# Feed-forward down projection: weight sums prepared one product at a time, prefetch paced by slot count, vector-side engines in program order

A Trainium2 kernel in Tile, reviewed for correctness before it was run.

## The reference

~~~python
import math
import jax, jax.numpy as jnp
from jax import lax
import numpy as np
D_MODEL = 1024
BATCH = 1
SEQ = 512
DEPTH = 2
CHUNK = 64
Q_BLOCK = 128
N_MIXERS = 2
MEM_LEN = 256
MEM_WIDTH = D_MODEL // 4
MEM_HEADS = 4
MEM_HEAD_DIM = MEM_WIDTH // MEM_HEADS
TOKEN_WIDTH = D_MODEL - MEM_WIDTH
MIX_WIDTH = TOKEN_WIDTH + MEM_WIDTH
DIFF_HEAD_DIM = 64
DIFF_HEADS = TOKEN_WIDTH // (2 * DIFF_HEAD_DIM)
DIFF_PROJ = 3 * TOKEN_WIDTH + MEM_WIDTH
GLA_HEADS = 4
GLA_V_DIM = TOKEN_WIDTH // GLA_HEADS
GLA_K_DIM = GLA_V_DIM // 2
GLA_GATE_RANK = 16
GLA_GATE_TAU = 16.0
GLA_PROJ = 2 * GLA_HEADS * GLA_K_DIM + 2 * TOKEN_WIDTH + GLA_GATE_RANK + MEM_WIDTH
REL_BUCKETS = 32
REL_MAX_DIST = 128
D_FF = ((8 * D_MODEL // 3 + 127) // 128) * 128
CONV_WIDTH = 3
EPS = 1e-6
N_DIFF_LAYERS = (DEPTH + N_MIXERS - 1) // N_MIXERS
N_GLA_LAYERS = DEPTH // N_MIXERS
kernel_name = 'hybrid_diffattn_gla_memxattn_convffn'
def rms_norm(x, g):
    xf = x.astype(jnp.float32)
    y = xf * lax.rsqrt(jnp.mean(xf * xf, axis=-1, keepdims=True) + EPS)
    return (y * g.astype(jnp.float32)).astype(x.dtype)
def t5_bucket(rel):
    half = REL_BUCKETS // 2
    max_exact = half // 2
    ret = jnp.where(rel > 0, half, 0)
    n = jnp.abs(rel)
    nf = jnp.maximum(n, 1).astype(jnp.float32)
    large = max_exact + (jnp.log(nf / max_exact) / math.log(REL_MAX_DIST / max_exact)
                         * (half - max_exact)).astype(jnp.int32)
    large = jnp.minimum(large, half - 1)
    return ret + jnp.where(n < max_exact, n, large)
def diff_attention(q, k, v, qk_norm_g, lam_vecs, out_norm_g, rel_bias, lam_init):
    B, S = q.shape[0], q.shape[1]
    H, d = DIFF_HEADS, DIFF_HEAD_DIM
    nb = S // Q_BLOCK
    q = rms_norm(q, qk_norm_g[0]) * (d ** -0.5)
    k = rms_norm(k, qk_norm_g[1])
    q = q.transpose(0, 2, 3, 1, 4)
    k = k.transpose(0, 2, 3, 1, 4)
    v = v.transpose(0, 2, 1, 3)
    lv = lam_vecs.astype(jnp.float32)
    lam = jnp.exp(jnp.sum(lv[0] * lv[1])) - jnp.exp(jnp.sum(lv[2] * lv[3])) + lam_init
    table = rel_bias.astype(jnp.float32)
    key_pos = jnp.arange(S)
    key_chunk = key_pos // CHUNK
    q_blocks = jnp.moveaxis(q.reshape(B, H, 2, nb, Q_BLOCK, d), 3, 0)
    def attend_block(args):
        qb, b_idx = args
        q_pos = b_idx * Q_BLOCK + jnp.arange(Q_BLOCK)
        logits = jnp.einsum('bhmqd,bhmkd->bhmqk', qb, k).astype(jnp.float32)
        bias = table[t5_bucket(key_pos[None, :] - q_pos[:, None])]
        logits = logits + jnp.transpose(bias, (2, 0, 1))[None, :, None]
        visible = key_chunk[None, :] <= (q_pos // CHUNK)[:, None]
        logits = jnp.where(visible, logits, -jnp.inf)
        p = jax.nn.softmax(logits, axis=-1)
        w = p[:, :, 0] - lam * p[:, :, 1]
        return jnp.einsum('bhqk,bhkv->bhqv', w.astype(v.dtype), v)
    o = lax.map(attend_block, (q_blocks, jnp.arange(nb)))
    o = o.transpose(1, 0, 3, 2, 4).reshape(B, S, H, 2 * d)
    o = rms_norm(o, out_norm_g) * (1.0 - lam_init)
    return o.reshape(B, S, H * 2 * d)
def gla_attention(q, k, v, r, gate_low, gate_w, gate_b, out_norm_g):
    B, S = q.shape[0], q.shape[1]
    H, dk, dv = GLA_HEADS, GLA_K_DIM, GLA_V_DIM
    nc = S // CHUNK
    f32 = jnp.float32
    log_a = jax.nn.log_sigmoid((gate_low @ gate_w + gate_b).astype(f32)) / GLA_GATE_TAU
    def to_chunks(t, dim):
        return t.astype(f32).reshape(B, nc, CHUNK, H, dim).transpose(0, 3, 1, 2, 4)
    qc = to_chunks(q, dk) * (dk ** -0.5)
    kc = to_chunks(k, dk)
    vc = to_chunks(v, dv)
    g = jnp.cumsum(to_chunks(log_a, dk), axis=3)
    g_end = g[:, :, :, -1:, :]
    eg, ieg = jnp.exp(g), jnp.exp(-g)
    a_past = jnp.einsum('bhnqd,bhnkd->bhnqk', qc * eg, kc * ieg)
    a_future = jnp.einsum('bhnqd,bhnkd->bhnqk', qc * ieg, kc * eg)
    t_idx = jnp.arange(CHUNK)
    scores = jnp.where(t_idx[None, :] <= t_idx[:, None], a_past, a_future)
    intra = jnp.einsum('bhnqk,bhnkv->bhnqv', scores, vc)
    kv = jnp.einsum('bhnkd,bhnkv->bhndv', kc * jnp.exp(g_end - g), vc)
    decay = jnp.exp(g_end[:, :, :, 0, :])
    def step(state, inp):
        kv_n, dec_n = inp
        return dec_n[..., None] * state + kv_n, state
    _, s_prev = lax.scan(step, jnp.zeros((B, H, dk, dv), f32),
                         (jnp.moveaxis(kv, 2, 0), jnp.moveaxis(decay, 2, 0)))
    inter = jnp.einsum('bhnqd,nbhdv->bhnqv', qc * eg, s_prev)
    o = (intra + inter).transpose(0, 2, 3, 1, 4).reshape(B, S, H, dv)
    o = rms_norm(o, out_norm_g).reshape(B, S, H * dv)
    return (o * jax.nn.silu(r.astype(f32))).astype(r.dtype)
def memory_cross_attention(q, mem, mem_norm_g, w_kv, qk_norm_g):
    B, S = q.shape[0], q.shape[1]
    M = mem.shape[1]
    q = q.reshape(B, S, MEM_HEADS, MEM_HEAD_DIM)
    kv = rms_norm(mem, mem_norm_g) @ w_kv
    k, v = jnp.split(kv, 2, axis=-1)
    k = k.reshape(B, M, MEM_HEADS, MEM_HEAD_DIM)
    v = v.reshape(B, M, MEM_HEADS, MEM_HEAD_DIM)
    q = rms_norm(q, qk_norm_g[0]) * (MEM_HEAD_DIM ** -0.5)
    k = rms_norm(k, qk_norm_g[1])
    logits = jnp.einsum('bqhd,bkhd->bhqk', q, k).astype(jnp.float32)
    p = jax.nn.softmax(logits, axis=-1)
    o = jnp.einsum('bhqk,bkhd->bqhd', p.astype(v.dtype), v)
    return o.reshape(B, S, MEM_WIDTH)
def conv_ffn(h, w_up, conv_w, conv_b, w_down):
    u = h @ w_up
    c = lax.conv_general_dilated(u, conv_w[:, None, :].astype(u.dtype), window_strides=(1,),
                                 padding=[(CONV_WIDTH - 1, 0)],
                                 dimension_numbers=('NWC', 'WIO', 'NWC'),
                                 feature_group_count=u.shape[-1]) + conv_b
    a, g = jnp.split(c, 2, axis=-1)
    return (jax.nn.silu(g) * a) @ w_down
def setup_inputs(seed: int = 0) -> dict:
    key = jax.random.key(seed)
    ks = jax.random.split(key, 21)
    f32 = jnp.float32
    def nrm(k, shape, scale):
        return jax.random.normal(k, shape, f32) * scale
    def gain(k, shape):
        return 1.0 + 0.05 * jax.random.normal(k, shape, f32)
    return {
        'x': nrm(ks[0], (BATCH, SEQ, D_MODEL), 1.0),
        'mem': nrm(ks[1], (BATCH, MEM_LEN, D_MODEL), 1.0),
        'rel_bias': nrm(ks[2], (REL_BUCKETS, DIFF_HEADS), 0.5),
        'attn_norm': gain(ks[3], (DEPTH, D_MODEL)),
        'ffn_norm': gain(ks[4], (DEPTH, D_MODEL)),
        'mem_norm': gain(ks[5], (DEPTH, D_MODEL)),
        'w_in_diff': nrm(ks[6], (N_DIFF_LAYERS, D_MODEL, DIFF_PROJ), D_MODEL ** -0.5),
        'diff_qk_norm': gain(ks[7], (N_DIFF_LAYERS, 2, DIFF_HEAD_DIM)),
        'diff_lambda': nrm(ks[8], (N_DIFF_LAYERS, 4, DIFF_HEAD_DIM), 0.1),
        'diff_out_norm': gain(ks[9], (N_DIFF_LAYERS, 2 * DIFF_HEAD_DIM)),
        'w_in_gla': nrm(ks[10], (N_GLA_LAYERS, D_MODEL, GLA_PROJ), D_MODEL ** -0.5),
        'gla_gate_w': nrm(ks[11], (N_GLA_LAYERS, GLA_GATE_RANK, GLA_HEADS * GLA_K_DIM), GLA_GATE_RANK ** -0.5),
        'gla_gate_b': nrm(ks[12], (N_GLA_LAYERS, GLA_HEADS * GLA_K_DIM), 0.1),
        'gla_out_norm': gain(ks[13], (N_GLA_LAYERS, GLA_V_DIM)),
        'w_mem_kv': nrm(ks[14], (DEPTH, D_MODEL, 2 * MEM_WIDTH), D_MODEL ** -0.5),
        'mem_qk_norm': gain(ks[15], (DEPTH, 2, MEM_HEAD_DIM)),
        'w_out': nrm(ks[16], (DEPTH, MIX_WIDTH, D_MODEL), MIX_WIDTH ** -0.5),
        'w_up': nrm(ks[17], (DEPTH, D_MODEL, 2 * D_FF), D_MODEL ** -0.5),
        'conv_w': nrm(ks[18], (DEPTH, CONV_WIDTH, 2 * D_FF), CONV_WIDTH ** -0.5),
        'conv_b': nrm(ks[19], (DEPTH, 2 * D_FF), 0.02),
        'w_down': nrm(ks[20], (DEPTH, D_FF, D_MODEL), D_FF ** -0.5),
    }
def reference(x, mem, rel_bias, attn_norm, ffn_norm, mem_norm, w_in_diff, diff_qk_norm,
              diff_lambda, diff_out_norm, w_in_gla, gla_gate_w, gla_gate_b, gla_out_norm,
              w_mem_kv, mem_qk_norm, w_out, w_up, conv_w, conv_b, w_down):
    B, S = x.shape[0], x.shape[1]
    tw = TOKEN_WIDTH
    for i in range(DEPTH):
        h = rms_norm(x, attn_norm[i])
        j = i // N_MIXERS
        if i % N_MIXERS == 0:
            proj = h @ w_in_diff[j]
            q = proj[..., :tw].reshape(B, S, DIFF_HEADS, 2, DIFF_HEAD_DIM)
            k = proj[..., tw:2 * tw].reshape(B, S, DIFF_HEADS, 2, DIFF_HEAD_DIM)
            v = proj[..., 2 * tw:3 * tw].reshape(B, S, DIFF_HEADS, 2 * DIFF_HEAD_DIM)
            mem_q = proj[..., 3 * tw:]
            lam_init = 0.8 - 0.6 * math.exp(-0.3 * i)
            mix = diff_attention(q, k, v, diff_qk_norm[j], diff_lambda[j], diff_out_norm[j],
                                 rel_bias, lam_init)
        else:
            proj = h @ w_in_gla[j]
            kw = GLA_HEADS * GLA_K_DIM
            q = proj[..., :kw]
            k = proj[..., kw:2 * kw]
            v = proj[..., 2 * kw:2 * kw + tw]
            r = proj[..., 2 * kw + tw:2 * kw + 2 * tw]
            gate_low = proj[..., 2 * kw + 2 * tw:2 * kw + 2 * tw + GLA_GATE_RANK]
            mem_q = proj[..., 2 * kw + 2 * tw + GLA_GATE_RANK:]
            mix = gla_attention(q, k, v, r, gate_low, gla_gate_w[j], gla_gate_b[j], gla_out_norm[j])
        cross = memory_cross_attention(mem_q, mem, mem_norm[i], w_mem_kv[i], mem_qk_norm[i])
        x = x + jnp.concatenate([mix.astype(x.dtype), cross.astype(x.dtype)], axis=-1) @ w_out[i]
        h = rms_norm(x, ffn_norm[i])
        x = x + conv_ffn(h, w_up[i], conv_w[i], conv_b[i], w_down[i])
    return x
_drawn_inputs = setup_inputs
def setup_inputs(seed=0):
    import zlib
    import numpy as np
    out = dict(_drawn_inputs(seed))
    spreads = {}
    factors = {'mem_norm': 8.0,
     'gla_gate_b': 3.493,
     'gla_out_norm': 12.316,
     'mem_qk_norm': 8.0,
     'conv_b': 2.956}
    for name, (base, spread) in spreads.items():
        noise = np.random.default_rng([zlib.crc32(name.encode()), seed]).standard_normal(out[name].shape)
        drawn = base * np.exp(spread * noise) if base else spread * noise
        out[name] = __import__('jax').numpy.asarray(drawn.astype(out[name].dtype))
    for name, factor in factors.items():
        out[name] = (out[name] * factor).astype(out[name].dtype)
    return out
~~~

## The kernel before

This version passed the check below.

Parts that the change does not touch are left out, as marked.

~~~python
import math
from bisect import bisect
from collections import deque
from contextlib import ExitStack
from itertools import cycle
import concourse.bass as bass
import concourse.tile as tile
from concourse import mybir
from concourse._compat import with_exitstack
F32 = mybir.dt.float32
F32R = mybir.dt.float32r
I32 = mybir.dt.int32
AF = mybir.ActivationFunctionType
ALU = mybir.AluOpType
AX = mybir.AxisListType
PSUM = bass.MemoryType.PSUM
DRAM = bass.MemoryType.DRAM
D = 1024
S = 512
KT = D // 128
NB = S // 128
MEM = 256
DFF = 2816
NJ = 2 * DFF // 128
EPS = 1e-6
LAM_INIT = 0.8 - 0.6 * math.exp(-0.3 * 0)
WTILE = 1024
GROUPS = (3, 4, 4)
XS = 36
WB = 5
RAWS = 6
STEPS, FILL = (8, 14, 20, 26), (3.2, 2.5, 1.2, 0.8, 1.3)
K8 = tuple(range(KT))
C4 = tuple(range(4))
PASS = ([[(c, (0, 1, 2)) for c in C4], [(c, (3, 6, 7, 4, 5)) for c in C4]],
        [[(c, (0, 1, 2, 6, 7)) for c in (0, 1, 2)] + [(3, (0, 1, 2))],
         [(c, (3, 4, 5)) for c in (0, 1, 2)] + [(3, (6, 7, 3, 4, 5))]])
def _ffn():
    steps, q = [], 0
    for i, nq in enumerate(GROUPS):
        steps += [("up", t) for t in range(2 * q + (i > 0), 2 * (q + nq) + (i + 1 < len(GROUPS)))]
        steps.append(("down", i))
        q += nq
    return steps
def _pieces():
    plan = []
    def piece(key, name, i, ks, *ranges):
        plan.append((key, name, i, ks, ranges))
    for l in range(2):
        if l == 0:
            w = "w_in_diff"
            piece(("qk", 0), w, 0, K8, (0, 256), (768, 1024))
            piece(("vm", 0), w, 0, K8, (1536, 1792), (2304, 2560))
            piece(("qk", 1), w, 0, K8, (256, 512), (1024, 1280))
            piece(("kv", 0), "w_mem_kv", 0, K8, (0, 512))
            piece(("v", 1), w, 0, K8, (1792, 2304))
            piece(("qk", 2), w, 0, K8, (512, 768), (1280, 1536))
            piece(("kv", 1), "w_mem_kv", 1, K8, (0, 512))
        else:
            w = "w_in_gla"
            piece(("gm", 1), w, 0, K8, (2304, 2576))
            for c in range(5):
                piece(("g", c), w, 0, K8, (512 * c, min(512 * c + 512, 2304)))
        for i, part in enumerate(PASS[l]):
            for c, ks in part:
                piece(("o", l, i, c), "w_out", l, ks, (256 * c, 256 * c + 256))
        base = 0
        for what, i in _ffn():
            if what == "up":
                for h in range(2):
                    f = DFF * h + 128 * i
                    piece(("u", l, i, h), "w_up", l, K8, (f, f + 128))
            else:
                for c in range(2):
                    piece(("dn", l, i, c), "w_down", l, GROUPS[i], (512 * c, 512 * c + 512))
    return plan
def _blocks():
    out = []
    for key, name, i, ks, ranges in _pieces():
        w = sum(b - a for a, b in ranges)
        if key[0] == "dn":
            base, (f, _) = sum(GROUPS[:key[2]]), ranges[0]
            ks = [tuple(2 * q + j for q in range(base, base + ks)) for j in range(2)]
            out.append([(name, i, ks[j], ((f + 256 * h, f + 256 * h + 256),), 256)
                        for h, j in ((0, 0), (1, 0), (1, 1), (0, 1))])
            continue
        step = WTILE // w
        out.append([(name, i, ks[j:j + step], ranges, w) for j in range(0, len(ks), step)])
    return out
class Filler:
    def __init__(self):
        self.q = deque()
        self.credit = 0.0
    def add(self, cost, fn):
        self.q.append((cost, fn))
    def mark(self, name):
        self.q.append((0.0, name))
    def _pop(self):
        cost, fn = self.q.popleft()
        if isinstance(fn, str):
            return fn
        fn()
        self.credit -= cost
        return None
    def fill(self, us):
        self.credit = min(self.credit, 0.0) + us
        while self.q and (self.credit > 0 or isinstance(self.q[0][1], str)):
            self._pop()
    def need(self, name):
        if any(fn == name for _, fn in self.q):
            credit = self.credit
            while self._pop() != name:
                pass
            self.credit = credit
    def flush(self):
        while self.q:
            self._pop()
        self.credit = 0.0
@with_exitstack
def trunk(ctx, tc, head_d, x_t, mem_t, wpack, cols_a_d, cols_d, conv_d, gate_d, rel_bias, diff_lambda, consts, onehot, out):
    nc = tc.nc
    mm = nc.tensor.matmul
    V, A, G = nc.vector, nc.scalar, nc.gpsimd
    perm = ctx.enter_context(tc.tile_pool(name="perm", bufs=1))
    xs = ctx.enter_context(tc.tile_pool(name="xs", bufs=1))
    wp = ctx.enter_context(tc.tile_pool(name="wp", bufs=2))
    cp = ctx.enter_context(tc.tile_pool(name="cp", bufs=4))
    ps = ctx.enter_context(tc.tile_pool(name="ps", bufs=2, space=PSUM))
    dr = ctx.enter_context(tc.tile_pool(name="dr", bufs=1, space=DRAM))
    ctx.enter_context(tc.manual_schedule(engines={mybir.EngineType.PE}))
    def bank(tag):
        return ps.tile([128, 512], F32, name=f"ps_{tag}", tag=tag)
    def xtile():
        return xs.tile([128, S], F32, name="xt", tag="xs", bufs=XS)
    def split_tiles(pool=None, tag="xs", bufs=XS):
        pool = pool or xs
        return (pool.tile([128, S], F32R, name=tag + "h", tag=tag, bufs=bufs),
                pool.tile([128, S], F32R, name=tag + "l", tag=tag, bufs=bufs))
    def small(name, bufs=None):
        return cp.tile([128, 16], F32, name=name, tag=name, bufs=bufs)
    def blk(b, w=128):
        return slice(w * b, w * b + w)
    C = perm.tile([128, 768], F32, name="C")
    ident, U, BEU = C[:, 0:128], C[:, 128:256], C[:, 256:384]
    MP, MF = C[:, 384:512].bitcast(I32), C[:, 512:640].bitcast(I32)
    ones = C[:, 640:768]
    eps = perm.tile([128, 1], F32, name="eps")
# ... lines 148 to 157 left out
    def rsqrt(src, n, inv, on_dve=False, y=None):
        v, t = small("rs_v")[:, :n], small("rs_t")[:, :n]
        y = small("rs_y")[:, :n] if y is None else y
        V.tensor_scalar(v, src, inv, EPS, op0=ALU.mult, op1=ALU.add)
        if on_dve:
            V.tensor_scalar(t.bitcast(I32), v.bitcast(I32), 1, None, op0=ALU.logical_shift_right)
            V.tensor_scalar(y.bitcast(I32), t.bitcast(I32), -1.0, 1597463007.0, op0=ALU.mult, op1=ALU.add)
            newton(v, y, t)
            newton(v, y, t)
        else:
            A.activation(y, src, AF.Ln, scale=inv, bias=eps)
            A.activation(y, y, AF.Exp, scale=-0.5)
        newton(v, y, t)
        return y
    plan, blocks, made = _pieces(), _blocks(), []
    at = [0]
    def split_weights(c, raw, hi, lo, pin=False):
        ins = A.copy(hi[:, c], raw[:, c])
        if pin:
            tc.keep_in_program_order(ins)
        V.tensor_sub(lo[:, c], raw[:, c], hi[:, c].bitcast(F32))
    def raw_tile():
        return wp.tile([128, WTILE], F32, name="raw", tag="raw", bufs=RAWS)
    def load_raw(raw, n):
        nc.sync.dma_start(raw[:, :n], wpack[at[0], :, :n])
        at[0] += 1
        return raw
    def make_sums(todo, c):
        n = len(todo[0][2]) * 256
        r11, r21, r22, r12 = (load_raw(raw_tile(), n) for _ in range(4))
        s1, s2 = raw_tile(), raw_tile()
        G.tensor_add(s1[:, :n], r21[:, :n], r22[:, :n])
        G.tensor_sub(s2[:, :n], s1[:, :n], r11[:, :n])
        parts = {}
        def give(name, raw):
            hi, lo = (wp.tile([128, WTILE], F32R, name=t, tag=t, bufs=WB) for t in ("whi", "wlo"))
            split_weights(slice(0, n), raw, hi, lo)
            parts[name] = hi, lo
        give("a11", r11)
        G.tensor_sub(r21[:, :n], r11[:, :n], r21[:, :n])
        give("s1", s1)
        if c == 0:
            give("a12", r12)
        give("s2", s2)
        if c == 1:
            give("a12", r12)
        G.tensor_sub(r12[:, :n], r12[:, :n], s2[:, :n])
        if c == 0:
            give("s4", r12)
        give("s3", r21)
        if c == 1:
            give("s4", r12)
        give("a22", r22)
        return parts
    def make_piece(raws=None, between=None):
        key = plan[len(made)][0]
        if key[0] == "dn":
            made.append(make_sums(blocks[len(made)], key[3]))
            return
        parts = []
        for i, (_, _, kk, _, w) in enumerate(blocks[len(made)]):
            n = len(kk)
            raw = load_raw(raw_tile(), n * w) if raws is None else raws[i]
            hi, lo = (wp.tile([128, WTILE], F32R, name=t, tag=t, bufs=WB) for t in ("whi", "wlo"))
            if between is not None and i == 3:
                between()
            split_weights(slice(0, n * w), raw, hi, lo, len(made) == 2)
            parts += [(hi[:, blk(j, w)], lo[:, blk(j, w)]) for j in range(n)]
        made.append(parts)
    used = [0]
    def weights(key):
        i = used[0]
        assert plan[i][0] == key, (plan[i][0], key)
        while len(made) < min(i + (4 if key[0] == "u" else 2), len(plan)):
            make_piece()
        used[0] += 1
        parts, made[i] = made[i], None
        return parts
    def split(hi, lo, src, gain):
        A.activation(hi, src, AF.Copy, scale=gain)
        V.scalar_tensor_tensor(lo, src, gain, hi.bitcast(F32), op0=ALU.mult, op1=ALU.subtract)
    F = Filler()
    def gemm(sh, sl, nb, key, w, evac, hook=None):
        got, open_ = [], {}
        def unit(b, k0, k1):
            if not got:
                got.extend(weights(key))
            if k0 == 0:
                open_[b] = bank("mm")[:, :w]
            p = open_[b]
            for k in range(k0, k1):
                hi, lo = got[k]
                mm(p, sh[k][:, blk(b)], hi, start=k == 0, stop=False)
                mm(p, sh[k][:, blk(b)], lo, start=False, stop=False)
                mm(p, sl[k][:, blk(b)], hi, start=False, stop=k == KT - 1)
            if k1 == KT:
                if hook is not None and b == 0:
                    hook()
                evac(b, open_.pop(b))
        for b in range(nb):
            for k in range(0, KT, 2):
                F.add(6 * w / 2370.0, lambda b=b, k=k: unit(b, k, k + 2))
    def product(p, parts, n, pairs, ids=None):
        ids = range(len(parts)) if ids is None else ids
        first, last = (ids[0], ids[-1]) if len(ids) == len(parts) else (0, len(parts) - 1)
        for i in ids:
            (hi, lo), (bh, bl) = parts[i], pairs[i]
            mm(p, hi[:, blk(n)], bh, start=i == first, stop=False)
            mm(p, hi[:, blk(n)], bl, start=False, stop=False)
            mm(p, lo[:, blk(n)], bh, start=False, stop=i == last)
    xT = [None] * KT
    xh, xl = [None] * KT, [None] * KT
    xres = dr.tile([KT, 128, S], F32, name="xres")
    bias_d = dr.tile([6, 640], F32, name="bias_d")
    cols_a = perm.tile([128, 32], F32, name="cols_a")
    cols = perm.tile([128, 26], F32, name="cols")
    cv = [perm.tile([128, 4, NJ], F32, name=f"cv{l}") for l in range(2)]
    gw = perm.tile([96, 384], F32, name="gw")
    nlam = perm.tile([128, 1], F32, name="nlam")
    kmT = [perm.tile([128, 2, MEM], F32, name=f"kmT{l}") for l in range(2)]
    vm = [perm.tile([128, 2, MEM], F32, name=f"vm{l}") for l in range(2)]
    r_x = perm.tile([128, 3, 4], F32, name="r_x")
    r_mem = perm.tile([128, 2], F32, name="r_mem")
    def col(i, t=cols):
        return t[:, i:i + 1]
    c_attn = lambda l, k: col(8 * l + k, cols_a)
    c_mem = lambda l, k: col(16 + 8 * l + k, cols_a)
    c_ffn = lambda l, k: col(8 * l + k)
    c_dq, c_dk = col(16), col(17)
    c_mq = lambda l: col(18 + 2 * l)
    c_mk = lambda l: col(19 + 2 * l)
    c_do = col(22)
    c_go = lambda t: col(23 + t)
    def group_norm(pool, y, nb, ng, d, on_dve=False):
        ss = small("ss")
# ... lines 293 to 299 left out
    def bias_rows(rb, oh, bs):
        for c in (slice(0, 512), slice(512, 640)):
            n = c.stop - c.start
            p = bank("lg")
# ... lines 304 to 315 left out
    def squares(src, acc):
        sq = xtile()
        A.activation(sq, src, AF.Square)
        if acc[0] is not None:
            V.tensor_add(sq, sq, acc[0])
        acc[0] = sq
    def token_rsqrt(tag, sq, nb, y, on_dve=False):
        p = bank(tag)
        for b in range(nb):
            mm(p[:, b:b + 1], sq[:, blk(b)], ones[:, 0:1], start=True, stop=True)
        return rsqrt(p[:, :nb], nb, 1.0 / D, on_dve, y=y)
    def small_vectors():
        for c in (c_dq, c_mq(0), c_mq(1)):
# ... lines 329 to 333 left out
    E = mybir.EngineType
    load = nc.sync.dma_start
    with tc.tile_pool(name="ini", bufs=1) as ip, tc.manual_schedule(engines={E.Activation, E.DVE, E.Pool, E.SP}):
        idle = ip.tile([128, 512], F32, name="idle")
        rb = ip.tile([32, 6], F32, name="rb")
        oh = ip.tile([32, 640], F32, name="oh")
# ... lines 340 to 345 left out
        raws = [ip.tile([128, WTILE], F32, name=f"raw{i}") for i in range(4)]
        A.dma_start(raws[0][:, blk(0, S)], wpack[0, :, blk(0, S)])
        head = ip.tile([128, 32 + S], F32, name="head")
        for c in (slice(0, 32 + S // 2), slice(32 + S // 2, 32 + S)):
            load(head[:, c], head_d[:, c])
        xT[0] = head[:, 32:]
# ... lines 352 to 359 left out
        load(oh, onehot)
        second = [load_raw(raw_tile(), WTILE) for _ in range(3)]
        load(cols, cols_d)
        load(lv, diff_lambda[0].rearrange("a b -> (a b)").partition_broadcast(128))
        parts, acc, split_w = [], [None], [None]
        made.append(parts)
        def operands(k):
            if k % 2 == 0:
                split_w[0] = [wp.tile([128, WTILE], F32R, name=n, tag=n, bufs=WB) for n in ("whi", "wlo")]
            c = blk(k % 2, S)
            hi, lo = split_w[0]
            xh[k], xl[k] = split_tiles()
            if k == 0:
                V.tensor_copy(hi[:, c], raws[0][:, c])
                V.tensor_sub(lo[:, c], raws[0][:, c], hi[:, c].bitcast(F32))
                for t in (blk(0, S // 2), blk(1, S // 2)):
                    split(xh[0][:, t], xl[0][:, t], xT[0][:, t], col(0, head))
            else:
                split(xh[k], xl[k], xT[k], col(k, head))
                split_weights(c, raws[k // 2], hi, lo)
            parts.append((hi[:, c], lo[:, c]))
            squares(xT[k], acc)
        operands(0)
        for k in range(KT):
            if k + 1 < KT:
                operands(k + 1)
            if k == 0:
                second.append(load_raw(raws[0], WTILE))
            if k == 4:
                bias_rows(rb, oh, bs)
            if k == KT - 2:
                make_piece(second, lambda: token_rsqrt("lg", acc[0], NB, r_x[:, 0]))
                weights(("qk", 0))
                small_vectors()
                for c in range(2):
                    load(bias_d[:, 512 * c:min(512 * c + 512, 640)], bs[c])
            hi, lo = parts[k]
            terms = (xh[k], hi), (xh[k], lo), (xl[k], hi)
            todo = [(b, i) for b in range(NB) for i in range(3)]
            for b, i in sorted(todo, key=lambda bi: bi[1]) if k == 0 else todo:
                xp, w = terms[i]
                mm(first[b], xp[:, blk(b)], w, start=k == 0 and i == 0, stop=k == KT - 1 and i == 2)
    load(C[:, 0:640], consts[:, 0:640])
    for i in range(4):
# ... lines 404 to 415 left out
    def mem_kv(l):
# ... lines 417 to 438 left out
        gemm(hs, ls, 2, ("kv", l), 512, ev,
             (lambda: token_rsqrt("lg", mem_acc[0], 2, r_mem)) if l == 0 else None)
        F.add(0.0, lambda: group_norm(None, km[0], 2, 4, 64))
        F.mark(f"kv{l}")
        return operands, keys
    class MemAttn:
        def __init__(self, pool, l, qm, mix, on_dve):
# ... lines 446 to 456 left out
        def logits(self, b):
# ... lines 458 to 463 left out
            for j in range(2):
                nm = small("nmm")
                V.tensor_reduce(nm[:, :2], pl[j].rearrange("p (a b) -> p a b", a=2), axis=AX.X, op=ALU.max,
                                negate=True)
                pe = xtile()
# ... lines 469 to 475 left out
        def turn(self, u):
# ... lines 477 to 480 left out
            pT = xtile()
            (V.tensor_copy if self.l or u % 2 == 0 else A.copy)(pT, pt)
            self.live[u] = pT
        def values(self, b):
            if b == 0:
                for hp in range(2):
                    self.mix[6 + hp] = split_tiles() if self.l else split_tiles(self.pool, "mx", 4)
            pT = self.live.pop(2 * b), self.live.pop(2 * b + 1)
            po = bank("sm" if self.l else "tp")
            for hp in range(2):
                for kb in range(2):
# ... lines 492 to 497 left out
    def diff_layer(pool, mix, acc):
        r = r_x[:, 0]
        qm = pool.tile([128, NB, MEM], F32, name="qm", bufs=1)
        v0 = pool.tile([128, NB, 256], F32, name="v0", bufs=1)
        v12 = pool.tile([128, NB, 512], F32, name="v12", bufs=1)
        vs = [v0, v12[:, :, 0:256], v12[:, :, 256:512]]
        qk = {}
        def halves(d0, d1):
            def ev(b, p):
                A.activation(d0[:, b], p[:, :256], AF.Copy, scale=r[:, b:b + 1])
                A.activation(d1[:, b], p[:, 256:], AF.Copy, scale=r[:, b:b + 1])
            return ev
        def project_qk(pr):
            qk[pr] = (pool.tile([128, NB, 256], F32, name="qs", bufs=1),
                      pool.tile([128, NB, 256], F32, name="ks", bufs=1))
# ... lines 513 to 518 left out
        def prepare(h):
            pr, j = divmod(h, 2)
            t2 = []
            for src, g, nm in zip(qk[pr], (c_dq, c_dk), ("qT", "kT")):
                dst = pool.tile([128, S], F32, name=nm, bufs=3)
# ... lines 524 to 526 left out
                A.activation(dst, p, AF.Copy, scale=g)
                t2.append(dst)
            sm = cp.tile([128, 16], F32, name="smd", tag="smd")
            heads[h] = dict(q=t2[0], k=t2[1], s2=sm.rearrange("p (m b) -> p m b", b=8),
                            nm=small("nmd"), rc=small("rcd"), v=vs[pr], j=j)
        live = {}
        def logits(u):
            h, i = divmod(u, 4)
            H = heads[h]
            nk = 128 * (i + 1)
            s2, nm, rc = H["s2"], H["nm"], H["rc"]
            if i == 0:
                bt = H["bt"] = pool.tile([128, S], F32, name="bt", bufs=2)
# ... lines 540 to 543 left out
            pls = bank("lg"), bank("lg")
            cuts = (0, nk) if i == 0 else (0, nk // 2, nk)
            for k0, k1 in zip(cuts, cuts[1:]):
                for m in range(2):
                    hh = blk(m, 64)
                    mm(pls[m][:, k0:k1], H["q"][hh, blk(i)], H["k"][hh, k0:k1], start=True, stop=True)
            for m in range(2):
# ... lines 551 to 553 left out
                V.tensor_tensor_reduce(
                    out=em[:, :nk], in0=pl[:, :nk], in1=H["bt"][:, 127 + 128 * i::-1], scale=-1.0,
                    scalar=1e38, op0=ALU.add, op1=ALU.min, accum_out=n1)
                A.activation(em[:, :nk], em[:, :nk], AF.Exp, scale=-1.0, bias=n1,
                             accum_out=s2[:, m, i:i + 1])
# ... lines 559 to 574 left out
        def values(u):
            h, i = divmod(u, 4)
            H = heads[h]
# ... lines 578 to 583 left out
            if i == 3:
# ... lines 585 to 590 left out
                o = H["o"] = pool.tile([128, NB, 128], F32, name="o", bufs=2)
                V.tensor_mul(o, po.rearrange("p (b d) -> p b d", d=128),
                             rs.unsqueeze(2).to_broadcast([128, NB, 128]))
        def finish(h):
            p = bank("tp")
            for b in range(NB):
# ... lines 597 to 600 left out
        qk[0] = (pool.tile([128, NB, 256], F32, name="qs", bufs=1),
                 pool.tile([128, NB, 256], F32, name="ks", bufs=1))
# ... lines 603 to 615 left out
        for t in range(28):
# ... lines 617 to 660 left out
            if t in (7, 8, 15, 16):
                prepare(2 * (t // 7) + (t + 1) % 8)
            if t % 4 == 3 and t >= 7:
                finish(t // 4 - 1)
        rest()
        F.flush()
    def gla_layer(pool, mix, acc):
        r = r_x[:, 2]
        qm = pool.tile([128, NB, MEM], F32, name="qm", bufs=1)
        q = pool.tile([128, NB, 384], F32, name="q", bufs=1)
        k = pool.tile([128, NB, 384], F32, name="k", bufs=1)
        v = pool.tile([128, NB, 768], F32, name="gv", bufs=1)
        rr = pool.tile([128, NB, 768], F32, name="rr", bufs=1)
        gl = pool.tile([128, NB, 16], F32, name="gl", bufs=1)
# ... lines 675 to 702 left out
        F.mark("qk")
        gemm(xh, xl, NB, ("g", 2), 512, lambda b, p: copy(v[:, b, 256:], p, b))
        F.mark("v")
        gemm(xh, xl, NB, ("g", 3), 512, lambda b, p: ev_r(b, p, 0, 512))
        F.mark("r0")
        gemm(xh, xl, NB, ("g", 4), 256, lambda b, p: ev_r(b, p, 512, 256))
        F.mark("r1")
        ma = MemAttn(pool, 1, qm, mix, True)
# ... lines 711 to 727 left out
        for h in range(4):
# ... lines 729 to 733 left out
            A.activation(t, t, AF.Ln, bias=1.0)
            V.scalar_tensor_tensor(la, pz[:96], 0.0, t, op0=ALU.min, op1=ALU.subtract)
            sums.append(pool.tile([96, S], F32, name=f"gs{h}", bufs=1))
            V.tensor_tensor_scan(sums[h], keep, la, 0.0, op0=ALU.mult, op1=ALU.add)
# ... lines 738 to 771 left out
        def products(h):
# ... lines 773 to 779 left out
            x = qx[h] = pool.tile([96, NB, 192], F32, name="qx", bufs=2)
# ... lines 781 to 802 left out
        def turn_keys(h):
# ... lines 804 to 806 left out
            kd[h] = pool.tile([128, 3, 96], F32, name="kd", bufs=1)
            A.copy(kd[h].rearrange("p b d -> p (b d)"), pt[:, :288])
        state = {}
        def states(h, b2):
            if h:
                F.need("v")
            p = bank("lg")
            bs = (0, 1) if b2 == 0 else (2,)
            for b in bs:
                mm(p[:96, blk(b % 2, 192)], kd[h][:, b], v[:, b, blk(h, 192)], start=True, stop=True)
            for b in bs:
                sl = p[:96, blk(b % 2, 192)]
                sn = pool.tile([96, 192], F32, name="st", bufs=4)
                if b == 0:
                    V.tensor_copy(sn, sl)
                else:
                    V.scalar_tensor_tensor(sn, state[b - 1], e2[h][:, b:b + 1], sl, op0=ALU.mult, op1=ALU.add)
                state[b] = sn
        def outputs(h, b2):
            hv = blk(h, 192)
            if b2 == 0:
                o_[h] = pool.tile([128, NB, 192], F32, name="go", bufs=2)
# ... lines 829 to 835 left out
        def gate(pair):
            F.need(f"r{pair}")
            for h in (2 * pair, 2 * pair + 1):
                V.tensor_mul(rr[:, :, blk(h, 192)], rr[:, :, blk(h, 192)], o_[h])
        def finish(pair):
            for t in range(3 * pair, 3 * pair + 3):
                p = bank("tp")
# ... lines 843 to 854 left out
        for h in range(4):
# ... lines 856 to 874 left out
            if h == 2:
                finish(0)
                load_x(xres)
                out_proj(1, mix, 0, None)
        gate(1)
        F.fill(8.0)
        finish(1)
        F.flush()
    def load_x(src):
# ... lines 884 to 886 left out
    def update(n, p, gain, acc):
        V.tensor_add(xT[n], xT[n], p)
        if gain is not None:
            settle(n, gain, acc)
    def settle(n, gain, acc):
# ... lines 892 to 894 left out
    def out_proj(l, mix, part, acc, late=None):
        got, kk = {}, dict(PASS[l][part])
        turns = cycle(("mm", "mm", "sm", "sm") if late is not None else ("mm", "sm") if acc else ("mm",))
        def unit(n, i):
            c, ks = n // 2, kk[n // 2]
            if i == 0:
                if c not in got:
                    got[c] = weights(("o", l, part, c))
                got["p", n] = bank(next(turns))
            p = got["p", n]
            product(p, got[c], n % 2, [mix[k] for k in ks], (i,))
            if i == len(ks) - 1:
                update(n, p, None if acc is None else (lambda k: c_ffn(l, k)), acc)
        def give(units):
            for u in units:
                F.add(0.65, lambda u=u: unit(*u))
        units = [(2 * c + n, i) for c, ks in PASS[l][part] for n in range(2) for i in range(len(ks))]
        if late is None:
            return give(units)
        early = [u for u in units if u[0] < 4 and kk[u[0] // 2][u[1]] != late]
        give([u for u in early if u[0] < 3])
        return lambda: give([u for u in early if u[0] == 3] + [u for u in units if u not in early])
    def ffn(pool, l, acc):
        rB = pool.tile([128, S], F32, name="rB", bufs=1)
        us = pool.tile([128, 4 * (S + 32)], F32, name="us", bufs=1)
# ... lines 920 to 922 left out
        nu = [0]
        def up(parts):
            i = nu[0]
            nu[0] += 1
            p = bank("mm" if i % 4 < 2 else "sm")
            product(p, parts, 0, list(zip(xh, xl)))
            return p, us[i % 4]
        def conv(p, u, j):
            V.tensor_mul(u[:, 2:], p, rB)
            c = pool.tile([128, S], F32, name="cvo", bufs=6)
            A.activation(c, u[:, 2:], AF.Identity, scale=cv[l][:, 2, j:j + 1], bias=cv[l][:, 3, j:j + 1])
            V.scalar_tensor_tensor(c, u[:, 1:S + 1], cv[l][:, 1, j:j + 1], c, op0=ALU.mult, op1=ALU.add)
            V.scalar_tensor_tensor(c, u[:, 0:S], cv[l][:, 0, j:j + 1], c, op0=ALU.mult, op1=ALU.add)
            return c
        def row_scales(sq):
            p = bank("tp")
# ... lines 939 to 944 left out
        def middle(n, m, op, prev):
            lo, hi = m[:, blk(0, 256)], m[:, blk(1, 256)]
            def put(dst, src):
                A.copy(dst[:, :, 0:256], src)
                V.tensor_sub(dst[:, :, 256:512], src, dst[:, :, 0:256].bitcast(F32))
            one = lambda t: t.rearrange("p (a b) -> p a b", a=1)
            if n == 0:
                t = pool.tile([128, 4, 256], F32, name="mt", bufs=1)
                b11, t1 = (xs.tile([128, S], F32R, name=x, tag="xs", bufs=XS) for x in ("b11", "t1"))
                G.tensor_sub(t[:, 0], hi, lo)
                put(one(b11), one(lo))
                put(one(t1), t[:, 0:1])
                op.update(b11=b11, t1=t1)
                return t, hi
            t, hi0 = prev
            G.tensor_sub(t[:, 1], hi, t[:, 0])
            G.tensor_sub(t[:, 2], hi, hi0)
            G.tensor_sub(t[:, 3], lo, t[:, 1])
            r = pool.tile([128, 5, S], F32R, name="mid", bufs=max(GROUPS))
            put(r[:, 0:2], m.rearrange("p (a b) -> p a b", a=2))
            put(r[:, 2:5], t[:, 1:4])
            op.update(zip(("b21", "b22", "t2", "t3", "t4"), (r[:, i] for i in range(5))))
        def down(g, mids, finish):
            last, ks = len(mids) - 1, tuple(range(len(mids)))
            parts, banks = {}, {}
            def step(c, tag, w, m, ks=ks, start=False):
                if c not in parts:
                    parts[c] = weights(("dn", l, g, c))
                if start:
                    banks[c, tag] = bank(tag)
                p = banks[c, tag]
                hi, lo = parts[c][w]
                for k in ks:
                    mv = mids[k][m]
                    for n in range(2):
                        o, ws = p[:, blk(n, 256)], slice(256 * k + 128 * n, 256 * k + 128 * n + 128)
                        terms = (hi, mv[:, 0:256]), (hi, mv[:, 256:512]), (lo, mv[:, 0:256])
                        for i, (a, b) in enumerate(terms):
                            mm(o, a[:, ws], b, start=start and (k, n, i) == (0, 0, 0), stop=k == last and i == 2,
                               skip_group_check=True)
            def add(c, tag, f, t):
                for n in range(2):
                    x = xT[4 * c + 2 * f + n][:, blk(t, 256)]
                    V.tensor_add(x, x, banks[c, tag][:, blk(n, 256)])
            def done(c, f):
                for n in range(2):
                    finish(4 * c + 2 * f + n)
            step(0, "lg", "a11", "b11", ks[:-1], True)
            step(0, "tp", "s1", "t1", ks[:-1], True)
            step(0, "mm", "a12", "b21", ks[:-1], True)
            step(0, "lg", "a11", "b11", ks[-1:])
            add(0, "lg", 0, 0)
            step(0, "tp", "s1", "t1", ks[-1:])
            add(0, "tp", 1, 1)
            step(0, "mm", "a12", "b21", ks[-1:])
            add(0, "mm", 0, 0)
            step(0, "lg", "s2", "t2")
            add(0, "lg", 0, 1)
            step(0, "tp", "s4", "b22")
            add(0, "tp", 0, 1)
            done(0, 0)
            step(0, "lg", "s3", "t3")
            add(0, "lg", 1, 1)
            step(1, "lg", "a11", "b11", start=True)
            add(1, "lg", 0, 0)
            step(0, "lg", "a22", "t4")
            add(0, "lg", 1, 0)
            done(0, 1)
            step(1, "tp", "s1", "t1", start=True)
            add(1, "tp", 1, 1)
            step(1, "lg", "s2", "t2")
            add(1, "lg", 0, 1)
            step(1, "mm", "a12", "b21", start=True)
            add(1, "mm", 0, 0)
            step(1, "lg", "s3", "t3")
            add(1, "lg", 1, 1)
            step(1, "tp", "s4", "b22")
            add(1, "tp", 0, 1)
            done(1, 0)
            step(1, "lg", "a22", "t4")
            add(1, "lg", 1, 0)
            done(1, 1)
        acc2, mids, live = [None], [], []
        def finish(n):
            if l == 0:
                settle(n, lambda k: c_attn(1, k), acc2)
                nc.sync.dma_start(xres[n], xT[n])
            else:
                nc.sync.dma_start(out[n], xT[n])
        for what, i in _ffn():
            if what == "up":
                ua = up(weights(("u", l, i, 0)))
                if i == 0:
                    row_scales(acc[0])
                ug = up(weights(("u", l, i, 1)))
                ca = conv(*ua, i)
                cg = conv(*ug, 22 + i)
                A.activation(cg, cg, AF.Silu)
                V.tensor_mul(ca, ca, cg)
                if i % 2 == 0:
                    live = [{}, None]
                    mids.append(live[0])
                live[1] = middle(i % 2, ca, *live)
            else:
                n, last = GROUPS[i], i == len(GROUPS) - 1
                if last and l == 0:
                    tables("natural_log_exp_and_others")
                down(i, mids[:n], finish if last else lambda n: None)
                mids = mids[n:]
        return acc2
    acc = None
    for l in range(2):
        with tc.tile_pool(name=f"at{l}", bufs=2) as pool:
            mix = [None] * 8
            sums, acc = acc, [None]
            if l == 0:
                diff_layer(pool, mix, acc)
            else:
                gla_layer(pool, mix, sums)
                out_proj(1, mix, len(PASS[1]) - 1, acc)
                F.flush()
        with tc.tile_pool(name=f"ff{l}", bufs=2) as pool:
            acc = ffn(pool, l, acc)
def _constants():
    import numpy as np
    i = np.arange(128)
    same = (i[:, None] // 64) == (i[None, :] // 64)
    le = i[:, None] <= i[None, :]
    c = np.zeros((128, 768), np.float32)
# ... lines 1074 to 1080 left out
    n = np.abs(rel)
    large = 8 + sum((n >= t).astype(np.int64) for t in (12, 16, 23, 32, 46, 64, 91))
    bucket = np.where(n < 8, n, large) + np.where(rel > 0, 16, 0)
    onehot = (np.arange(32)[:, None] == bucket[None, :]).astype(np.float32)
    return c, np.ascontiguousarray(onehot[:, ::-1])
def kernel(**inputs):
    import numpy as np
# ... lines 1088 to 1094 left out
    def wide(a, n):
        return a.reshape(n, 128).T
    blocks = [b for piece in _blocks() for b in piece]
    wpack = np.zeros((len(blocks), 128, WTILE), np.float32)
    for i, (name, l, ks, ranges, w) in enumerate(blocks):
        t = f[name][l].reshape(-1, 128, f[name].shape[-1])[list(ks)]
        t = np.concatenate([t[:, :, a:b] for a, b in ranges], axis=-1)
        wpack[i, :, :len(ks) * w] = t.transpose(1, 0, 2).reshape(128, -1)
    go = f["gla_out_norm"][0]
    two = lambda a: np.concatenate([a, a], axis=-1).reshape(-1, 128).T
    cols_a = np.concatenate([wide(f["attn_norm"], 16), wide(f["mem_norm"], 16)], axis=1)
    layouts = {
# ... lines 1107 to 1122 left out
    for name, a in layouts.items():
        a = np.ascontiguousarray(a)
        arrays[f"in_{name}_dram"] = a
        args.append(nc.dram_tensor(f"in_{name}_dram", a.shape, mybir.dt.from_np(a.dtype),
                                   kind="ExternalInput").ap())
    args.append(nc.dram_tensor("out_0_dram", (KT, 128, S), F32, kind="ExternalOutput").ap())
    with _tile.TileContext(nc) as tc:
        trunk(tc, *args)
    r = _run(nc, [arrays], core_ids=[0])
    return np.ascontiguousarray(r.results[0]["out_0_dram"].reshape(D, S).T).reshape(1, S, D)
~~~

## The change

The down projection uses seven block products per half of the output columns, each needing its own split weight operand. Instead of building all seven operands of a half at once, the plan now lists the fourteen operands of a group in the order the tensor engine uses them, and `make_sum` builds one per piece. `weights` looks ahead as far as the `WB` slots of split weights allow. Inside `down`, the scalar, vector and Pool engines follow program order, so weight splits interleave predictably with the additions that drain PSUM.

~~~diff
--- before.py
+++ after.py
@@ -28,8 +28,10 @@
 GROUPS = (3, 4, 4)
 XS = 36
 WB = 5
 RAWS = 6
+DOWN = ((0, "a11"), (0, "s1"), (0, "a12"), (0, "s2"), (0, "s4"), (0, "s3"), (1, "a11"), (0, "a22"),
+        (1, "s1"), (1, "s2"), (1, "a12"), (1, "s3"), (1, "s4"), (1, "a22"))
 STEPS, FILL = (8, 14, 20, 26), (3.2, 2.5, 1.2, 0.8, 1.3)
 K8 = tuple(range(KT))
 C4 = tuple(range(4))
 PASS = ([[(c, (0, 1, 2)) for c in C4], [(c, (3, 6, 7, 4, 5)) for c in C4]],
@@ -70,20 +72,20 @@
                 for h in range(2):
                     f = DFF * h + 128 * i
                     piece(("u", l, i, h), "w_up", l, K8, (f, f + 128))
             else:
-                for c in range(2):
-                    piece(("dn", l, i, c), "w_down", l, GROUPS[i], (512 * c, 512 * c + 512))
+                for c, name in DOWN:
+                    piece(("d", l, i, c, name), "w_down", l, (), (512 * c, 512 * c + 512))
     return plan
 def _blocks():
     out = []
     for key, name, i, ks, ranges in _pieces():
         w = sum(b - a for a, b in ranges)
-        if key[0] == "dn":
+        if key[0] == "d":
             base, (f, _) = sum(GROUPS[:key[2]]), ranges[0]
-            ks = [tuple(2 * q + j for q in range(base, base + ks)) for j in range(2)]
+            ks = [tuple(2 * q + j for q in range(base, base + GROUPS[key[2]])) for j in range(2)]
             out.append([(name, i, ks[j], ((f + 256 * h, f + 256 * h + 256),), 256)
-                        for h, j in ((0, 0), (1, 0), (1, 1), (0, 1))])
+                        for h, j in ((0, 0), (1, 0), (1, 1), (0, 1))] if key[4] == "a11" else [])
             continue
         step = WTILE // w
         out.append([(name, i, ks[j:j + step], ranges, w) for j in range(0, len(ks), step)])
     return out
@@ -181,39 +183,30 @@
     def load_raw(raw, n):
         nc.sync.dma_start(raw[:, :n], wpack[at[0], :, :n])
         at[0] += 1
         return raw
-    def make_sums(todo, c):
-        n = len(todo[0][2]) * 256
-        r11, r21, r22, r12 = (load_raw(raw_tile(), n) for _ in range(4))
-        s1, s2 = raw_tile(), raw_tile()
-        G.tensor_add(s1[:, :n], r21[:, :n], r22[:, :n])
-        G.tensor_sub(s2[:, :n], s1[:, :n], r11[:, :n])
-        parts = {}
-        def give(name, raw):
-            hi, lo = (wp.tile([128, WTILE], F32R, name=t, tag=t, bufs=WB) for t in ("whi", "wlo"))
-            split_weights(slice(0, n), raw, hi, lo)
-            parts[name] = hi, lo
-        give("a11", r11)
-        G.tensor_sub(r21[:, :n], r11[:, :n], r21[:, :n])
-        give("s1", s1)
-        if c == 0:
-            give("a12", r12)
-        give("s2", s2)
-        if c == 1:
-            give("a12", r12)
-        G.tensor_sub(r12[:, :n], r12[:, :n], s2[:, :n])
-        if c == 0:
-            give("s4", r12)
-        give("s3", r21)
-        if c == 1:
-            give("s4", r12)
-        give("a22", r22)
-        return parts
+    wsums = {}
+    def make_sum(key, todo):
+        n, name = 256 * GROUPS[key[2]], key[4]
+        r = wsums.setdefault(key[:4], {})
+        v = lambda t: r[t][:, :n]
+        if name == "a11":
+            for t in ("a11", "s3", "a22", "a12"):
+                r[t] = load_raw(raw_tile(), n)
+            r["s1"], r["s2"] = raw_tile(), raw_tile()
+            G.tensor_add(v("s1"), v("s3"), v("a22"))
+            G.tensor_sub(v("s2"), v("s1"), v("a11"))
+            G.tensor_sub(v("s3"), v("a11"), v("s3"))
+        if name == "s4":
+            r["s4"] = r["a12"]
+            G.tensor_sub(v("s4"), v("s4"), v("s2"))
+        hi, lo = (wp.tile([128, WTILE], F32R, name=t, tag=t, bufs=WB) for t in ("whi", "wlo"))
+        split_weights(slice(0, n), r[name], hi, lo)
+        return hi, lo
     def make_piece(raws=None, between=None):
         key = plan[len(made)][0]
-        if key[0] == "dn":
-            made.append(make_sums(blocks[len(made)], key[3]))
+        if key[0] == "d":
+            made.append(make_sum(key, blocks[len(made)]))
             return
         parts = []
         for i, (_, _, kk, _, w) in enumerate(blocks[len(made)]):
             n = len(kk)
@@ -227,9 +220,11 @@
     used = [0]
     def weights(key):
         i = used[0]
         assert plan[i][0] == key, (plan[i][0], key)
-        while len(made) < min(i + (4 if key[0] == "u" else 2), len(plan)):
+        size = lambda j: max(len(blocks[j]), 1) if plan[j][0][0] != "d" else 1
+        while len(made) <= i or (len(made) < len(plan) and (
+                sum(map(size, range(i, len(made) + 1))) <= WB if key[0] in "ud" else len(made) < i + 2)):
             make_piece()
         used[0] += 1
         parts, made[i] = made[i], None
         return parts
@@ -967,14 +962,14 @@
         def down(g, mids, finish):
             last, ks = len(mids) - 1, tuple(range(len(mids)))
             parts, banks = {}, {}
             def step(c, tag, w, m, ks=ks, start=False):
-                if c not in parts:
-                    parts[c] = weights(("dn", l, g, c))
+                if (c, w) not in parts:
+                    parts[c, w] = weights(("d", l, g, c, w))
                 if start:
                     banks[c, tag] = bank(tag)
                 p = banks[c, tag]
-                hi, lo = parts[c][w]
+                hi, lo = parts[c, w]
                 for k in ks:
                     mv = mids[k][m]
                     for n in range(2):
                         o, ws = p[:, blk(n, 256)], slice(256 * k + 128 * n, 256 * k + 128 * n + 128)
@@ -1048,9 +1043,10 @@
             else:
                 n, last = GROUPS[i], i == len(GROUPS) - 1
                 if last and l == 0:
                     tables("natural_log_exp_and_others")
-                down(i, mids[:n], finish if last else lambda n: None)
+                with tc.manual_schedule(engines={E.Activation, E.DVE, E.Pool}):
+                    down(i, mids[:n], finish if last else lambda n: None)
                 mids = mids[n:]
         return acc2
     acc = None
     for l in range(2):
~~~

## The check

The check is the build for the chip, then a run in the instruction-level simulator with its race detector on. The run must end, and the outputs must be finite and agree with the reference within bounds. The ways it can end:

A. it passes
B. a data race: two accesses to the same memory (SBUF, PSUM or DRAM) that nothing orders, a PSUM bank conflict among them
C. a semaphore race: a wait that different increments can meet, or an increment or clear that is not ordered with a wait and can change what the wait sees
D. deadlock or hang: instructions wait on each other for ever, whether the build finds the cycle, the simulator stops, or the run times out
E. NaN or inf turns up in an output or on the way
F. wrong values: finite, but they differ from the reference by more than the check allows
G. a read of memory that was never written or still holds another tile's data, or an access out of bounds
H. the build refuses the kernel: no space, an operand or instruction that the hardware rules do not allow, or a check of the builder such as low-precision accumulation
I. the chip stops the program with an error

## The review, before the run

**Slot order under fixed engine order (most risk).** Number the pieces of a group by `DOWN`: 0 a11, 1 s1, 2 a12, 3 s2, 4 s4, 5 s3, 6 a11', 7 a22, 8 s1', 9 s2', 10 a12', 11 s3', 12 s4', 13 a22'. A prime marks c=1.

`weights(i)` makes pieces through i+4. That count assumes everything before i is finished. It is not at the start, because `ks[:-1]` leaves a11, s1 and a12 open together.
- Piece 5, made at `weights(1)`, needs the whi/wlo slot of a11. Piece 6, made at `weights(2)`, needs that of s1. Both are freed by matmuls emitted later.
- The scalar engine waits at copy s3, and the vector engine at sub s3 and sub a11', ahead of `add(0, "lg", 0, 0)`.
- PE runs a11, s1 and a12 up to the last k, then a11 last, then s1 last. These need only pieces 0–2 and `middle` results emitted before the region, so both waits end.
- Piece 7 takes the slot of a12 after its last matmul. From there piece n+5 waits for piece n, whose matmuls are already emitted. PE retires pieces in exactly plan order.

**Raw tiles, `RAWS = 6`.** Piece 6 asks for six while the old a22 raw is held until piece 7 is split.
- Five old raws come free: a11, s1, s2, a12/s4, and s3 after sub s3. They serve r11', r21', r22', r12' and s1'.
- s2' needs the sixth, so Pool stops at `G.tensor_sub(v("s2"), v("s1"), v("a11"))` until a22 is split.
- That split reads only the old raw and needs the a12 slot. It follows copy a11' on the scalar engine and the first three adds on the vector engine. None of these needs Pool's s2', and a11' reads only r11'.
- Piece 8 needs s1', which Pool computes before s2'. Piece 9, emitted after the a22 split, needs s2'. No cycle, even if slots were handed out as a strict ring.

**PE against the adds.** s2 waits for the first lg add, s4 for the tp add, s3 for the second lg add. On the vector engine each add precedes any split that needs the PE step it gates. For example, sub s2' needs PE s4, which needs add tp(1,1), already earlier.

**Crossing into the next pieces.** `weights(10..13)` make four up pieces of one block each. At layer 0's last group, `gm` has three blocks: rejected at 10 (4+3=7) and 11 (6), accepted at 12 (2+3=5). `g0` is then rejected. At the end of the plan, `len(made) < len(plan)` short-circuits before indexing.

**Settling at layer 0's last group.** Its operations now sit in the same engine order. In `xs` there are 8 xT, 8 b11/t1, 16 new halves and about 2 squares: 34 of 36. The old halves are freed by the last up matmuls.

**Packing.** Only `a11` entries carry blocks. Load order a11, s3, a22, a12 equals (0,0),(1,0),(1,1),(0,1), as before. `at[0]` advances in plan order on both sides. n is 768 or 1024.

**Algebra and reuse.** s1=r21+r22, s2=s1−r11, s3=r11−r21, s4=a12−s2, as before. `r["s4"] = r["a12"]` is overwritten after the a12 split in both halves (2<4, 10<12), and s2 is split earlier. The dependencies are visible to Tile.

**Keys.** The `step` sequence matches `DOWN`, so the assert holds. `key[0] in "ud"` is true only for "u" and "d"; other keys keep look-ahead two.

**PSUM.** Banks, start flags and adds are unchanged. Each start covers the whole bank, consistent with the clearing rule in the Trainium skill, "PSUM — Partial Sum Buffer". Two banks per tag suffice.

**Numerics and unwritten reads.** Operands and accumulation order are the same. Every raw range read was loaded or summed over the same n.

**Least trust:** piece 6, which relies on later instructions of other engines for a weight slot and a raw slot. It is safe if the fixed order is per engine, and would stall if it were one order across engines.

A 0.84, B 0.01, C 0.01, D 0.09, E 0.01, F 0.01, G 0.01, H 0.02, I 0.00

Forecast: A.

## The result

The version passed the check.

## An earlier try

An earlier version of this change deadlocked:

~~~text
DeadlockException: Deadlock detected!
Tile whi_5816 (needed by I-5818, InstTensorCopy from kernel.py::177) is waiting for a slot of tag 'whi' (without tag= or offset=, a tile's tag is its name) of pool 'wp' (bufs=5); all of that tag's slots are held by whi_5733, whi_5765, whi_5771, whi_5777, whi_5810.
Tile raw_5876 (needed by I-5877, InstDMACopy from kernel.py::184) is waiting for a slot of tag 'raw' (without tag= or offset=, a tile's tag is its name) of pool 'wp' (bufs=6); all of that tag's slots are held by raw_5814, raw_5820, raw_5826, raw_5858, raw_5864, raw_5870.
If the tiles on a line above must be live at the same time, raise bufs= for their tag or give some of them another tag.
  line 1123, in kernel: with _tile.TileContext(nc) as tc:
~~~

From that version to this one:

~~~diff
--- before.py
+++ after.py
@@ -215,19 +215,21 @@
             if between is not None and i == 3:
                 between()
             split_weights(slice(0, n * w), raw, hi, lo, len(made) == 2)
             parts += [(hi[:, blk(j, w)], lo[:, blk(j, w)]) for j in range(n)]
         made.append(parts)
     used = [0]
     def weights(key):
         i = used[0]
         assert plan[i][0] == key, (plan[i][0], key)
-        while len(made) < min(i + (WB if key[0] in "ud" else 2), len(plan)):
+        size = lambda j: max(len(blocks[j]), 1) if plan[j][0][0] != "d" else 1
+        while len(made) <= i or (len(made) < len(plan) and (
+                sum(map(size, range(i, len(made) + 1))) <= WB if key[0] in "ud" else len(made) < i + 2)):
             make_piece()
         used[0] += 1
         parts, made[i] = made[i], None
         return parts
     def split(hi, lo, src, gain):
         A.activation(hi, src, AF.Copy, scale=gain)
         V.scalar_tensor_tensor(lo, src, gain, hi.bitcast(F32), op0=ALU.mult, op1=ALU.subtract)
     F = Filler()
     def gemm(sh, sl, nb, key, w, evac, hook=None):
@@ -1036,19 +1038,19 @@
                 V.tensor_mul(ca, ca, cg)
                 if i % 2 == 0:
                     live = [{}, None]
                     mids.append(live[0])
                 live[1] = middle(i % 2, ca, *live)
             else:
                 n, last = GROUPS[i], i == len(GROUPS) - 1
                 if last and l == 0:
                     tables("natural_log_exp_and_others")
-                with tc.manual_schedule(engines={E.Activation, E.DVE}):
+                with tc.manual_schedule(engines={E.Activation, E.DVE, E.Pool}):
                     down(i, mids[:n], finish if last else lambda n: None)
                 mids = mids[n:]
         return acc2
     acc = None
     for l in range(2):
         with tc.tile_pool(name=f"at{l}", bufs=2) as pool:
             mix = [None] * 8
             sums, acc = acc, [None]
             if l == 0:
~~~

## Which parts matter

Each of these was run through the same check:

- the change without its part at lines 81 to 215 (from `if key[0] == "dn":`) of the kernel before: was refused by the build ("ValueError: not enough values to unpack (expected 2, got 0) /   line 1072, in trunk: acc = ffn(pool, l, acc) /   line 1057, in ffn: down(i, mids[:n], finish if last else lambda n: None)")

## Why

**What the earlier try shows.** That try bounded the look-ahead by pieces, `i + (WB if key[0] in "ud" else 2)`, although one piece can need several of the five `whi` slots. The tile numbers can be counted out on layer 0's last group, assuming each tile and each instruction takes one number. All gaps fit.
- `whi_5733` is c=1 `a22`, made when c=1 `s2` is fetched. Four numbers for the split, 24 matmuls and two adds lead to 5763.
- Fetching c=1 `a12` then makes `("gm", 1)`. It has three blocks of six numbers each: `whi_5765`, `whi_5771`, `whi_5777`. A bank, 24 matmuls and two adds lead to 5808.
- Fetching c=1 `s3` makes `("g", 0)`, which has four blocks. The first takes `whi_5810`, the fifth slot. The second needs `whi_5816` and waits.

The holders therefore precede the waiter in code, and the instructions that release them follow it. `gm` and `g` are read in layer 1. `a22` is read by the last step of `down`.

That step writes the same lg bank that `add(1, "lg", 1, 1)` must read first. That add stands behind the subtraction of the second `g` block on the vector engine, and the subtraction needs the blocked copy. So PE waits for the add, the add for the split, and the split for a slot.

Even the `a22` slot would serve only one more block. The raw line follows from this: `raw_5814`, `raw_5820` and `raw_5826` wait for their splits, and the next piece holds the other three.

**What holds now.** `sum(map(size, range(i, len(made) + 1))) <= WB` counts slots.
- At c=1 `s3`, two remaining products plus `a22` and `gm` would be 1+1+1+3=6, so `gm` is refused.
- At c=1 `s4`, `gm` is accepted with 1+1+3=5. Its splits take the slots of c=1 `s2`, `a12` and `s3`, whose matmuls are already emitted and wait on nothing later. `add(1, "lg", 1, 1)`, which the `a22` step needs, is already emitted too.
- `("g", 0)` is refused at the last two fetches and is made only after `down`.

**The start of a group.** `s3` and c=1 `a11` take the slots of `a11` and `s1`, whose last matmuls come later in code. They still run: `step(0, "lg", "a11", "b11", ks[-1:])` and its `s1` twin need only earlier splits and `middle` results, and no add gates them. An add of the same bank emitted after the waiting split and before the last step would have put that split ahead of its own release (not run).

**Raw tiles.** The c=1 half wants six while the c=0 `a22` raw still lives. Only Pool's second sum, and the third behind it on Pool, wait for it. The `a22` split that frees it does not depend on that sum.

**Plan, packing and makers agree.** Only `a11` carries blocks, in the order in which `make_sum` loads them. With the part at lines 81 to 215 left out, `_blocks` gives "d" keys an empty list and `make_piece` an empty piece. The unpacking `hi, lo = parts[c, w]` then fails, as the build reported.

**Values.** The sums, the overwrite `r["s4"] = r["a12"]` after the `a12` split, and the PSUM starts and adds match the version before.

**Not settled.** The passing version differs from the earlier try in two ways: the slot count, and Pool added to `manual_schedule`. They were not run apart. The counted cycle runs through PE, the scalar engine and the vector engine without Pool, so the slot count alone should break it. Whether Pool's fixed order is needed is not run. No run shows a speed gain.

## On a chip

The pass does not measure time: the Trainium skill, "SBUF — State Buffer", says a Vector instruction with two SBUF inputs and a GpSimd instruction that reads SBUF block each other, and `split_weights` and `make_sum` put such pairs side by side. That can cost time and does not change values. Nothing shown includes a run on a chip.

## The review in hindsight

The forecast was right. The deciding step was the slot count at the crossing into layer 1: "rejected at 10 (4+3=7) and 11 (6), accepted at 12 (2+3=5)". Fetches 10 and 11 are those at which the earlier try made `gm` and `("g", 0)`, whose second block got no slot. Ordering the split of each new piece against the adds on the vector engine was also the right test: the earlier try failed exactly where a split stood before an add that PE needed.

One weakness is the ranking. The review named piece 6, at the start of a group, as the place of least trust, and gave the crossing four short sentences without saying what a looser bound would do there. The multi-block pieces `gm` and `("g", 0)` were the place where a count by pieces and a count by slots differ, and `step = WTILE // w` shows their three and four blocks. The arguments about the start of a group and the raw tiles agree with the pass, though no run tests them alone.

## What to carry to other kernels

When look-ahead is paced against a pool, count it in slots of the tag, and check the boundary where the plan moves to pieces of another size. Where engines follow program order, list for each early-made tile the instruction that frees its slot, and see whether that instruction waits on anything placed behind the blocked one. In a deadlock report, count tile numbers back to code: the holders can show which pieces were made too soon, and a second stalled tag may only follow from the first. When a plan's keys change, change the packer and the maker with it; here the mismatch was refused at build.
